# A change to a kernel

A Trainium2 kernel in Tile for eight cores. Each change is traced through the code before it is run; then its result is given, and at the end why.

## The inputs

From the reference program:

~~~python
D_MODEL = 2048
BATCH = 1
SEQ = 256
DEPTH = 1
GDN_HEADS = 8
GDN_DK = D_MODEL // 16
GDN_DV = D_MODEL // GDN_HEADS
GDN_QK = GDN_HEADS * GDN_DK
GDN_V = GDN_HEADS * GDN_DV
CONV_WIDTH = 4
RET_HEADS = 8
RET_DK = D_MODEL // 16
RET_DV = D_MODEL // RET_HEADS
RET_QK = RET_HEADS * RET_DK
RET_V = RET_HEADS * RET_DV
ROPE_BASE = 10000.0
CHUNK = 64
D_FF = ((8 * D_MODEL // 3 + 255) // 256) * 256
EPS = 1e-6
IN_SPLITS = (2 * GDN_QK + GDN_V, GDN_V, GDN_HEADS, GDN_HEADS,
             RET_QK, RET_QK, RET_V, RET_V, D_MODEL, D_MODEL)
N_IN = sum(IN_SPLITS)
kernel_name = "hybrid_gdn_retention_gated_merge"
_drawn_inputs = setup_float32
def setup_float32(seed: int = 0) -> dict:
    key = jax.random.key(0)
    ks = jax.random.split(key, 16)
    f32 = jnp.float32
    x = jax.random.normal(ks[0], (BATCH, SEQ, D_MODEL), f32)
    norm1_w = 1.0 + 0.02 * jax.random.normal(ks[1], (DEPTH, D_MODEL), f32)
    w_in = jax.random.normal(ks[2], (DEPTH, D_MODEL, N_IN), f32) * D_MODEL ** -0.5
    conv_w = jax.random.normal(ks[3], (DEPTH, CONV_WIDTH, 2 * GDN_QK + GDN_V), f32) * CONV_WIDTH ** -0.5
    a_log = jnp.log(jax.random.uniform(ks[4], (DEPTH, GDN_HEADS), f32, 1.0, 16.0))
    dt = jnp.exp(jax.random.uniform(ks[5], (DEPTH, GDN_HEADS), f32, float(np.log(1e-3)), float(np.log(1e-1))))
    dt_bias = dt + jnp.log(-jnp.expm1(-dt))
    gdn_norm_w = 1.0 + 0.02 * jax.random.normal(ks[6], (DEPTH, GDN_DV), f32)
    ret_norm_w = 1.0 + 0.02 * jax.random.normal(ks[7], (DEPTH, RET_V), f32)
    w_out = jax.random.normal(ks[8], (DEPTH, D_MODEL, D_MODEL), f32) * D_MODEL ** -0.5
    norm2_w = 1.0 + 0.02 * jax.random.normal(ks[9], (DEPTH, D_MODEL), f32)
    w_gate = jax.random.normal(ks[10], (DEPTH, D_MODEL, D_FF), f32) * D_MODEL ** -0.5
    w_up = jax.random.normal(ks[11], (DEPTH, D_MODEL, D_FF), f32) * D_MODEL ** -0.5
    w_down = jax.random.normal(ks[12], (DEPTH, D_FF, D_MODEL), f32) * D_FF ** -0.5
    norm_f_w = 1.0 + 0.02 * jax.random.normal(ks[13], (D_MODEL,), f32)
    return {"x": x, "norm1_w": norm1_w, "w_in": w_in, "conv_w": conv_w, "a_log": a_log,
            "dt_bias": dt_bias, "gdn_norm_w": gdn_norm_w, "ret_norm_w": ret_norm_w,
            "w_out": w_out, "norm2_w": norm2_w, "w_gate": w_gate, "w_up": w_up,
            "w_down": w_down, "norm_f_w": norm_f_w}
def setup_float32(seed=0):
    import zlib
    import numpy as np
    out = dict(_drawn_inputs(seed))
    spreads = {}
    factors = {'norm1_w': 3.097,
     'gdn_norm_w': 26.863,
     'ret_norm_w': 26.787,
     'norm2_w': 12.971,
     'norm_f_w': 7.703}
    for name, (base, spread) in spreads.items():
        noise = np.random.default_rng([zlib.crc32(name.encode()), seed]).standard_normal(out[name].shape)
        drawn = base * np.exp(spread * noise) if base else spread * noise
        out[name] = __import__('jax').numpy.asarray(drawn.astype(out[name].dtype))
    for name, factor in factors.items():
        out[name] = (out[name] * factor).astype(out[name].dtype)
    return out
def setup_inputs():
    return {k: jnp.asarray(v).astype(jnp.bfloat16) for k, v in setup_float32(0).items()}
~~~

## The kernel

This version passes the check below. Parts that the changes do not touch are left out, as marked.

~~~python
import heapq
from collections import deque
from contextlib import ExitStack, nullcontext
import numpy as np
import ml_dtypes
import concourse.bass as bass
import concourse.tile as tile
from concourse import mybir
BF = mybir.dt.bfloat16
F32 = mybir.dt.float32
A = mybir.AluOpType
AF = mybir.ActivationFunctionType
PE = mybir.EngineType.PE
CORES = ("core_a", "core_b", "hbm")
EPS = 1e-6
FLIGHT = 4
D = 2048
FF = 704
def input_shard_spec():
    col = (None, None, CORES)
    return {
        "w_out": col,
        "w_gate": col,
        "w_up": col,
        "w_down": col,
        "ret_norm_w": (None, CORES),
        "norm2_w": (None, CORES),
        "norm_f_w": (CORES,),
    }
# ... lines 30 to 32 left out
    lev = np.zeros((128, 128), np.float32)
# ... lines 34 to 37 left out
    small = np.concatenate([lev, lev.T], 1)
# ... lines 39 to 51 left out
class Pacer:
    def __init__(self):
        self.t = 0.0
        self.jobs = deque()
        self.due = []
        self.n = 0
    def at(self, delay, fn):
        self.n += 1
        heapq.heappush(self.due, (self.t + delay, self.n, fn))
    def _due(self):
        while self.due and self.due[0][0] <= self.t:
            heapq.heappop(self.due)[2]()
    def add(self, *jobs):
        self.jobs.extend(jobs)
    def step(self):
        self._due()
        while self.jobs:
            try:
                self.t += next(self.jobs[0])
                return True
            except StopIteration:
                self.jobs.popleft()
                self._due()
        return False
    def fill(self, ns):
        end = self.t + ns
        while self.t < end and self.step():
            pass
    def until(self, cond):
        while not cond():
            if not self.step():
                if cond() or not self.due:
                    break
                t, _, fn = heapq.heappop(self.due)
                self.t = max(self.t, t)
                fn()
def kernel(tc: tile.TileContext, ins: dict, outs: list) -> None:
# ... lines 89 to 96 left out
    V, S_, P_, T = nc.vector, nc.scalar, nc.gpsimd, nc.tensor
    pace = Pacer()
    with (
        tc.sbuf_pool(name="keep", bufs=1) as kp,
        tc.sbuf_pool(name="wpool", bufs=1) as wp,
        tc.sbuf_pool(name="work", bufs=1) as wk,
        tc.sbuf_pool(name="rot", bufs=2) as rt,
# ... lines 104 to 107 left out
    ):
        mixall = [kp.tile([128, 8, 256], BF, name=f"mixall{t}") for t in range(2)]
        hall = [kp.tile([128, 8, 256], BF, name=f"hall{t}") for t in range(2)]
        hss = [kp.tile([128, 8, 2], BF, name=f"hss{t}") for t in range(2)]
        wab = kp.tile([128, 8, 32], BF, name="wab")
        shared = mixall + hall + hss + [wab]
        with tc.collective(
            replica_groups=[list(range(8))], shared_outs=[s[:] for s in shared], sems=7
        ) as cc:
            def gather(idx, dst, src, cc=cc, ns=3000):
                inc = cc.remote_dma_broadcast_einops(
                    dst[:], src, remote_sem=cc.sems[idx], repeat="R p f -> S p R f"
                )
                cc.wait_inc(cc.sems[idx], inc, acquire=[dst[:]], expected_ns=ns)
            rows1 = wk.tile([16, 128], BF, name="rows1")
            ident_t = wk.tile([128, 128], BF, name="ident")
            V.memset(ident_t[:], 0.0)
            with tc.high_priority():
                P_.affine_select(
                    out=ident_t[:],
                    in_=ident_t[:],
# ... lines 129 to 134 left out
            ident = ident_t[:]
            xt = [wp.tile([128, D], BF, name=f"x{t}", offset=110592 + 4096 * t) for t in range(2)]
            sp_last = [None]
            def spq(dst, src):
                with tc.issue_after(sp_last[0].ins) if sp_last[0] else nullcontext():
                    sp_last[0] = nc.sync.dma_start(dst, src)
                return sp_last[0]
            def load_x(hf):
                for t in range(2):
                    (S_.dma_start if t > hf else spq)(
                        xt[t][:, hf * 1024 : (hf + 1) * 1024],
                        x[0, t * 128 : (t + 1) * 128, hf * 1024 : (hf + 1) * 1024],
                    )
            S_.dma_start(rows1[0:16, :], ins["norm1_w"][0, :].rearrange("(k c) -> k c", c=128))
            load_x(0)
            stream = []
            def bulk(dst, src, flight=4):
                d = spq(dst, src)
                if len(stream) >= flight:
                    tc.add_manual_dep(
# ... lines 155 to 162 left out
                return d
            pid = nc.partition_id()
            wc = wp.tile([128, 16, 768], BF, name="wc", offset=0)
            wt = wp.tile([128, 16, 1280], BF, name="wt", offset=24576)
            def load_in(dst, c0, off, n, ks=(0, 8), step=8):
                for k0 in ks:
                    bulk(
                        dst[:, k0 : k0 + step, c0 : c0 + n],
                        w_in[0, k0 * 128 : (k0 + step) * 128, bass.ds(off + pid * n, n)].rearrange(
                            "(k p) c -> p k c", p=128
                        ),
                    )
            load_in(wc, 256, 2048, 256, (0, 4), 4)
            wab_own = wk.tile([128, 2, 16], BF, name="wab_own")
            spq(
                wab_own[:],
                w_in[0, bass.ds(pid * 256, 256), 6144:6160].rearrange("(k p) c -> p k c", p=128),
            )
            alog_b = wk.tile([128, 2], BF, name="alog_b")
            P_.dma_start(alog_b[:, 1:2], ins["dt_bias"][0:1, bass.ds(pid, 1)].to_broadcast([128, 1]))
            P_.dma_start(alog_b[:, 0:1], ins["a_log"][0:1, bass.ds(pid, 1)].to_broadcast([128, 1]))
            gather(6, wab, wab_own[:].rearrange("p k c -> p (k c)"), ns=500)
            load_x(1)
            load_in(wc, 0, 1024, 128, (0, 4), 4)
            rows2 = wk.tile([4, 512], BF, name="rows2")
            for d0, c0, m in ((0, 1024, 128), (128, 0, 128), (256, 2048, 256)):
                P_.dma_start(rows2[:, d0 : d0 + m], ins["conv_w"][0, :, bass.ds(pid * m + c0, m)])
            load_in(wc, 0, 1024, 128, (8, 12), 4)
            small = wk.tile([128, 256], BF, name="small")
            spq(small[:], small_d[:, :])
            lev, levT = (small[:, 128 * i : 128 * i + 128] for i in range(2))
            load_in(wc, 256, 2048, 256, (8, 12), 4)
            load_in(wt, 0, 8208, 256)
            rotab = wk.tile([128, 769], BF, name="rotab")
# ... lines 197 to 199 left out
            load_in(wc, 640, 7184, 128)
            spq(rotab[:, 512:769], heads_d[bass.ds(pid, 1), :, :].rearrange("o p c -> p (o c)"))
            load_in(wt, 256, 4096, 256)
            gw = wk.tile([128, 256], BF, name="gw")
            rw = wk.tile([128, 256], BF, name="rw")
            rows3 = wk.tile([2, 128], BF, name="rows3")
            spq(gw[:], ins["gdn_norm_w"][0:1, :].to_broadcast([128, 256]))
            spq(rw[:], ins["ret_norm_w"][0:1, :].to_broadcast([128, 256]))
            spq(rows3[:], ins["norm2_w"][0, :].rearrange("(k c) -> k c", c=128))
            load_in(wt, 512, 12304, 256)
            load_in(wt, 768, 10256, 256)
            load_in(wt, 1024, 14352, 256)
            wo = wk.tile([128, 16, 256], BF, name="wo")
# ... lines 213 to 217 left out
            warm = wp.tile([128, 512], BF, name="warm", offset=118784)
            V.memset(warm[:], 0.0)
            warm_ps = pd.tile([128, 512], F32, name="dps")
            for _ in range(6):
                T.matmul(warm_ps[:], warm[:, 0:128], warm[:], start=True, stop=True)
            cst = wk.tile([128, 4], F32, name="cst")
            neghalf = cst[:, 0:2]
            P_.memset(neghalf, -0.5)
            P_.memset(cst[:, 2:3], 1.0)
            ones = wk.tile([128, 1], BF, name="ones")
            P_.memset(ones[:], 1.0)
            S_.preload_act_table_set("natural_log_exp_and_others")
            rk_i = [None]
            def rsqrt(out_, in_, n):
                rk_i[0] = P_.tensor_tensor(out_, in_, cst[:, 0:n], A.pow)
            cols1 = wk.tile([128, 16], F32, name="cols1")
            uT = wp.tile([128, 16, 256], BF, name="uT", offset=118784)
            st = wk.tile([128, 12], F32, name="st")
            ms, rs1, hr1 = st[:, 4:6], st[:, 6:8], st[:, 8:10]
            def xhalf(hf, t):
                half = xt[t][:, hf * 1024 : (hf + 1) * 1024]
                sq = wp.tile([128, 1024], BF, name=f"sq{hf}{t}", offset=65536 + 2048 * (2 * hf + t))
                acc = st[:, 2 * hf + t : 2 * hf + t + 1]
                ts = slice(t * 128, (t + 1) * 128)
                nv = 8 if hf else 5
                tp = pm.tile([128, nv, 128], BF, name="pmt")
                ta = pd.tile([128, 8 - nv, 128], BF, name="dps") if nv < 8 else None
                if hf + t == 0:
                    rows_ps = pm.tile([128, 16], BF, name="pmt")
                    T.transpose(rows_ps[:], rows1[0:16, :], ident[0:16, 0:16])
                    V.tensor_copy(cols1[:], rows_ps[:])
                for kk in range(8):
                    o_ = tp[:, kk, :] if kk < nv else ta[:, kk - nv, :]
                    T.transpose(o_, half[:, kk * 128 : (kk + 1) * 128], ident)
                ev = V.tensor_tensor(
                    uT[:, hf * 8 : hf * 8 + nv, ts],
                    tp[:],
                    cols1[:, hf * 8 : hf * 8 + nv].unsqueeze(2).to_broadcast([128, nv, 128]),
                    A.mult,
                )
                if hf == 0 and t:
                    with tc.issue_after(ev.ins):
                        V.tensor_tensor_reduce(sq[:], half, half, 1.0, 0.0, A.mult, A.add, acc)
                elif hf == 0:
                    S_.activation(sq[:], half, AF.Square, accum_out=acc)
                for kk in range(nv, 8):
                    k = hf * 8 + kk
                    last["ua"] = S_.activation(
                        uT[:, k, ts], ta[:, kk - nv, :], AF.Copy, scale=cols1[:, k : k + 1]
                    )
                if hf:
                    with tc.issue_after(last["ua"].ins):
                        last["sq"] = S_.activation(sq[:], half, AF.Square, accum_out=acc)
            last = {}
            xhalf(0, 0)
            xhalf(0, 1)
            def job_c(c0s, evacs):
                pss = [pd.tile([128, 256], F32, name="dps") for _ in c0s]
                for h4 in range(4):
                    for c0, ps in zip(c0s, pss):
                        for k in range(h4 * 4, h4 * 4 + 4):
                            T.matmul(
                                ps[:], wc[:, k, c0 : c0 + 128], uT[:, k, :], start=(k == 0), stop=(k == 15)
                            )
                            yield 131
                for ps, ev in zip(pss, evacs):
                    ev(ps)
            def job_t(t, c0, ev):
                ps = pd.tile([128, 256], F32, name="dps")
                for k in range(16):
                    T.matmul(
                        ps[:],
                        uT[:, k, t * 128 : (t + 1) * 128],
                        wt[:, k, c0 : c0 + 256],
                        start=(k == 0),
                        stop=(k == 15),
                    )
                    yield 131
                ev(ps)
            late = {}
            def ev_v(j):
                def f(ps):
                    late["v", j] = scaled(ps, last.get("X4", last["ksT"]) if j else last["kacc_i"])
                return f
            vjob = job_c([256, 384], [ev_v(0), ev_v(1)])
            for n, t in ((8, 0), (4, 1)):
                for _ in range(n):
                    next(vjob)
                xhalf(1, t)
            for _ in range(4):
                next(vjob)
            with tc.high_priority():
                V.tensor_tensor(ms, st[:, 0:2], st[:, 2:4], A.add)
                V.tensor_scalar(ms, ms, 1.0 / D, EPS, A.mult, A.add)
                rsqrt(rs1, ms, 2)
                V.tensor_scalar(hr1, rs1, 0.5, None, A.mult)
            def pair_of(src, n, name):
                hl = wk.tile([128, 2 * n], BF, name=name)
                V.tensor_copy(hl[:, 0:n], src)
                last["pair"] = V.tensor_tensor(hl[:, n : 2 * n], src, hl[:, 0:n], A.subtract)
                return hl
            def spread(ps, hl, n, c, rhs):
                for i in range(2):
                    col = hl[:, i * n + c : i * n + c + 1]
                    T.matmul(ps, col.to_broadcast([128, 128]), rhs, start=(i == 0), stop=(i == 1))
            with tc.high_priority():
                rs1_hl = pair_of(rs1, 2, "rs1hl")
            xo = wk.tile([128, 2, 256], BF, name="xo")
            for t in range(2):
                P_.tensor_copy(xo[:, t, :], xt[t][:, bass.ds(pid * 256, 256)])
            rrow = wk.tile([128, 256], F32, name="rrow")
            cols = wk.tile([128, 16], F32, name="cols")
            ksT = wk.tile([128, 256], BF, name="ksT")
            qsT = wk.tile([128, 256], BF, name="qsT")
            vsT = wk.tile([128, 2, 256], BF, name="vsT")
            def scaled(ps, after=None):
                pp = rt.tile([128, 256], F32, name="pp", bufs=3)
                with tc.high_priority(), tc.issue_after(after.ins) if after else nullcontext():
                    V.tensor_tensor(pp[:], ps[:], rrow[:], A.mult)
                return pp
            def conv(pp, r0, after=None):
                acc = rt.tile([128, 256], F32, name="cacc", bufs=3)
                w3 = cols[:, r0 + 3 : r0 + 4]
                if r0 and not after:
                    S_.activation(acc[:], pp[:], AF.Copy, scale=w3)
                else:
                    with tc.issue_after(after.ins) if after else nullcontext():
                        V.tensor_scalar(acc[:], pp[:], w3, None, A.mult)
                for j in range(1, 4):
                    w = cols[:, r0 + 3 - j : r0 + 4 - j]
                    with tc.issue_after(last["ghl"].ins) if j == 2 and not r0 else nullcontext():
                        i = V.scalar_tensor_tensor(
                            acc[:, j:256], pp[:, 0 : 256 - j], w, acc[:, j:256], A.mult, A.add
# ... lines 351 to 353 left out
                return acc
            def conv_silu(pp, r0, dst, after=None):
                acc = conv(pp, r0, after)
                with tc.issue_after(last["tab"].ins):
                    S_.activation(dst, acc[:], AF.Silu)
            def ev_k(ps):
                last["k_ps"] = ps
            def k_side(ps):
                rr_ps = pm.tile([128, 256], F32, name="pmt")
                for t in range(2):
                    spread(rr_ps[:, t * 128 : (t + 1) * 128], rs1_hl, 2, t, ident)
                with tc.high_priority():
                    last["rr"] = V.tensor_copy(rrow[:], rr_ps[:])
                    last["kpp"] = scaled(ps)
            def ev_q(ps):
                late["q"] = scaled(ps, last.get("X4"))
# ... lines 370 to 372 left out
            cv_ps = pm.tile([128, 16], BF, name="pmt")
# ... lines 374 to 377 left out
            ab_ps = pm.tile([128, 2, 16], F32, name="pmt")
            def ab_mm(t):
                for k in range(16):
                    T.matmul(
                        ab_ps[:, t, :],
                        uT[:, k, t * 128 : (t + 1) * 128],
                        wab[:, k // 2, (k % 2) * 16 : (k % 2 + 1) * 16],
                        start=(k == 0),
                        stop=(k == 15),
                    )
# ... lines 388 to 391 left out
            alog = wk.tile([128, 2], F32, name="alog")
            with tc.issue_after(last["sq"].ins):
                S_.copy(alog[:], alog_b[:])
            ab = wk.tile([128, 2, 2], F32, name="ab")
# ... lines 396 to 402 left out
            gs = wk.tile([128, 26], F32, name="gs")
# ... lines 404 to 423 left out
            th = wk.tile([128, 256], F32, name="th")
# ... lines 425 to 430 left out
            rot = [wk.tile([128, 256], BF, name=f"rot{s}") for s in range(2)]
            sc = wk.tile([128, 384], BF, name="sc")
            ready = set()
            pend = []
            def when(keys, fn):
                if all(k in ready for k in keys):
                    fn()
                else:
                    pend.append((keys, fn))
            at_t = {}
            def mark(key):
                ready.add(key)
                at_t[key] = pace.t
                for it in [p for p in pend if all(k in ready for k in p[0])]:
                    pend.remove(it)
                    it[1]()
            def ev_r(s):
                def f(ps):
                    raw = rt.tile([128, 256], BF, name="rraw", bufs=1)
                    hold = nullcontext() if s or "ZY" not in last else tc.issue_after(last["ZY"].ins)
                    with nullcontext() if s else tc.high_priority(), hold:
                        V.tensor_tensor(raw[:], ps[:], rrow[:], A.mult)
                    t1 = rt.tile([128, 256], BF, name="rt1", bufs=1)
                    P_.tensor_tensor(t1[:], raw[:], rotab[:, 0:256], A.mult)
                    t2 = rt.tile([128, 256], BF, name="rt2", bufs=2)
                    if s:
                        V.scalar_tensor_tensor(
                            t2[0:64, :], raw[64:128, :], -1.0, rotab[64:128, 256:512], A.mult, A.mult
                        )
                        V.tensor_tensor(t2[64:128, :], raw[0:64, :], rotab[0:64, 256:512], A.mult)
                        V.tensor_tensor(rot[s][:], t1[:], t2[:], A.add)
                    else:
                        P_.tensor_tensor(t2[0:64, :], raw[64:128, :], rotab[64:128, 256:512], A.mult)
                        P_.tensor_tensor(t2[64:128, :], raw[0:64, :], rotab[0:64, 256:512], A.mult)
                        P_.tensor_tensor(rot[s][0:64, :], t1[0:64, :], t2[0:64, :], A.subtract)
                        P_.tensor_tensor(rot[s][64:128, :], t1[64:128, :], t2[64:128, :], A.add)
                    ready.add(s)
                    if 0 in ready and 1 in ready:
                        pace.at(3900, scores)
                return f
            def scores():
                rq, rk_ = rot
                sc_ps = pm.tile([128, 384], F32, name="pmt")
                T.matmul(sc_ps[:, 0:256], rk_[:, 0:128], rq[:], start=True, stop=True)
                T.matmul(sc_ps[:, 256:384], rk_[:, 128:256], rq[:, 128:256], start=True, stop=True)
                V.tensor_tensor(sc[:, 0:256], sc_ps[:, 0:256], rotab[:, 512:768], A.mult)
                V.tensor_tensor(sc[:, 256:384], sc_ps[:, 256:384], rotab[:, 512:640], A.mult)
                ready.add("sc")
                for fn in waiting:
                    pace.at(2200, fn)
            waiting = []
            rv = [wk.tile([128, 256], BF, name=f"rv{t}") for t in range(2)]
            pb = [wk.tile([128, 256], BF, name=f"pb{t}") for t in range(2)]
            def ev_rv(t):
                def f(ps):
                    S_.activation(rv[t][:], ps[:], AF.Copy, scale=st[:, 6 + t : 7 + t])
                    if "sc" in ready:
                        pace.at(1500, lambda: ob(t))
                    elif t == 0:
                        waiting.append(lambda: ob(0))
                    else:
                        waiting.append(lambda: pace.at(5000, lambda: ob(1)))
                return f
            def ob(t):
                ob_ps = pm.tile([128, 256], F32, name="pmt")
# ... lines 496 to 500 left out
                with tc.high_priority() if t == 0 else nullcontext():
                    bst = rt.tile([128, 6], F32, name="bst")
                    V.bn_stats(bst[:], ob_ps[:])
                    mv = rt.tile([128, 4], F32, name="mv")
# ... lines 505 to 507 left out
                    obn = rt.tile([128, 256], BF, name="obn")
# ... lines 509 to 511 left out
            gt = [[wk.tile([128, 256], BF, name=f"gt{i}{t}") for i in range(4)] for t in range(2)]
            m1 = [wk.tile([128, 256], BF, name=f"m1{t}") for t in range(2)]
            def ev_g(t, i):
                def f(ps):
                    if i % 2 == 0:
                        S_.activation(gt[t][i][:], ps[:], AF.Silu, scale=st[:, 6 + t : 7 + t])
                    else:
                        S_.activation(gt[t][i][:], ps[:], AF.Tanh, scale=st[:, 8 + t : 9 + t])
                    if i == 1:
                        P_.tensor_tensor(m1[t][:], gt[t][0][:], gw[:], A.mult)
                        P_.tensor_tensor(gt[t][1][:], gt[t][1][:], m1[t][:], A.mult)
                        P_.tensor_tensor(m1[t][:], gt[t][1][:], m1[t][:], A.add)
                        mark(("m1", t))
                    if i == 3:
                        mx = rt.tile([128, 256], BF, name="mx")
                        def send():
                            mx_ps = pm.tile([128, 256], BF, name="pmt")
                            for j in range(2):
                                T.transpose(
                                    mx_ps[:, j * 128 : (j + 1) * 128], mx[:, j * 128 : (j + 1) * 128], ident
                                )
                            mxT = wk.tile([128, 256], BF, name=f"mxT{t}")
                            with tc.high_priority():
                                S_.copy(mxT[:], mx_ps[:])
                            gather(t, mixall[t], mxT[:])
                            pace.at((3400, 4500)[t], lambda: out_proj(t))
                        def mix():
                            with tc.high_priority():
                                V.scalar_tensor_tensor(
                                    gt[t][2][:], gt[t][3][:], 1.0, gt[t][2][:], A.add, A.mult
                                )
                                V.tensor_tensor(mx[:], gt[t][0][:], gt[t][2][:], A.add)
                            pace.at(max(at_t["ga", t] + 2300, at_t["pb", t] + 3100, pace.t + (1350, 1600)[t]) - pace.t, send)
                        when([("ga", t), ("sb", t)], mix)
                    if i == 2:
                        def gate_b():
                            with tc.high_priority() if t == 0 else nullcontext():
                                V.tensor_tensor(gt[t][2][:], gt[t][2][:], pb[t][:], A.mult)
                            mark(("sb", t))
                        when([("pb", t)], gate_b)
                return f
            h1 = [wk.tile([128, 2, 128], BF, name=f"h1_{t}") for t in range(2)]
            rs2 = [wk.tile([128, 128], F32, name=f"rs2_{t}") for t in range(2)]
            cols2 = wk.tile([128, 2], F32, name="cols2")
            xoT = wk.tile([128, 2, 256], BF, name="xoT")
            xc = wk.tile([128, 2, 256], F32, name="xc")
            def out_proj(t):
                ps = pd.tile([128, 2, 128], F32, name="dps")
# ... lines 560 to 569 left out
                hpay = wk.tile([128, 256], BF, name=f"hpay{t}")
                hsp = wk.tile([128, 2], BF, name=f"hsp{t}")
                for j in range(2):
# ... lines 573 to 579 left out
                    )
                gather(2 + t, hall[t], hpay[:])
                V.tensor_tensor(h1[t][:], ps[:], xoT[:, :, t * 128 : (t + 1) * 128], A.add)
                sq = rt.tile([128, 2, 128], BF, name="hsq")
                S_.activation(sq[:], h1[t][:], AF.Square)
                def send():
                    q_ps = pm.tile([128, 2], F32, name="pmt")
                    for j in range(2):
                        T.matmul(q_ps[:, j : j + 1], sq[:, j, :], ones[:], start=True, stop=True)
                    V.tensor_copy(hsp[:], q_ps[:])
                    gather(4 + t, hss[t], hsp[:])
                    ready.add(("hall", t))
                pace.at(1900, send)
            def rstd2(t):
                r2 = rt.tile([128, 4], F32, name="r2")
                V.reduce_sum(r2[:, 0:1], hss[t][:], axis=mybir.AxisListType.XY)
                V.tensor_scalar(r2[:, 1:2], r2[:, 0:1], 1.0 / D, EPS, A.mult, A.add)
                rsqrt(r2[:, 2:3], r2[:, 1:2], 1)
                hl = pair_of(r2[:, 2:3], 1, f"r2hl{t}")
                def f():
                    rp = pm.tile([128, 128], F32, name="pmt")
                    spread(rp[:], hl, 1, 0, ident)
                    V.tensor_copy(rs2[t][:], rp[:])
                return f
            pace.add(
                vjob,
                job_t(0, 0, ev_rv(0)),
                job_t(1, 0, ev_rv(1)),
                job_c([128], [ev_q]),
                job_c([512], [ev_r(0)]),
                job_c([640], [ev_r(1)]),
                job_t(0, 256, ev_g(0, 0)),
                job_t(0, 512, ev_g(0, 1)),
# ... lines 613 to 619 left out
            msl = wk.tile([128, 128], BF, name="msl")
            msl0 = wk.tile([128, 128], BF, name="msl0")
            muif = wk.tile([128, 128], BF, name="muif")
            P_.tensor_scalar(muif[:], levT, -1.0, None, A.is_ge)
            P_.tensor_scalar(msl[:], lev, 0.0, None, A.is_ge)
            P_.tensor_scalar(msl0[:], lev, 0.0, None, A.is_equal)
            mk = {l: wk.tile([128, 256], BF, name=f"mk{l}") for l in (1, 2, 3)}
            for l in mk:
                P_.tensor_scalar(mk[l][:], small[:, 0:256], float(l), None, A.is_equal)
            pace.fill(2900)
            g_ps = pm.tile([128, 258], F32, name="pmt")
            for t in range(2):
                spread(g_ps[:, t * 128 : (t + 1) * 128], g_hl, 2, t, muif[:])
            for i in range(2):
                T.matmul(
                    g_ps[:, 256:258], muif[:], g_hl[:, 2 * i : 2 * i + 2], start=(i == 0), stop=(i == 1)
                )
            gsb = wk.tile([128, 3], F32, name="gsb")
            dd = wp.tile([128, 256], F32, name="dd", offset=110592)
            lexp = wp.tile([128, 256], BF, name="lexp", offset=110592 + 2048)
            eg, ek = gs[:, 8:10], gs[:, 10:11]
            egrow = wk.tile([128, 128], BF, name="egrow")
            lm = wk.tile([128, 2, 128], BF, name="lm")
            lm0 = wk.tile([128, 2, 128], BF, name="lm0")
            lmT = wk.tile([128, 2, 128], BF, name="lmT")
            with tc.high_priority(), tc.issue_after(tab1.ins):
                V.tensor_scalar(gsb[:, 0:2], g_ps[:, 256:258], -1.0, None, A.mult)
                V.tensor_copy(gsb[:, 2:3], g_ps[:, 127:128])
                for t in range(2):
# ... lines 649 to 660 left out
                V.tensor_tensor(
                    lm0[:],
                    lexp[:].rearrange("p (t c) -> p t c", t=2),
                    msl0[:].unsqueeze(1).to_broadcast([128, 2, 128]),
                    A.mult,
                )
            with ExitStack() as es:
                for i in exps + [last["tanh_k"]]:
                    es.enter_context(tc.issue_after(i.ins))
                last["tab"] = S_.preload_act_table_set("silu_and_others")
            ss_ps = pm.tile([128, 2], F32, name="pmt")
            pace.fill(1500)
            kk_ps = pm.tile([128, 2, 128], F32, name="pmt")
            for t in range(2):
                ts = slice(t * 128, (t + 1) * 128)
                T.matmul(kk_ps[:, t, :], ksT[:, ts], ksT[:, ts], start=True, stop=True)
            with tc.high_priority():
                sqk = rt.tile([128, 256], BF, name="sqk")
# ... lines 679 to 684 left out
            attT = wk.tile([128, 2, 128], BF, name="attT")
            qgB = wk.tile([128, 128], BF, name="qgB")
            qe = wk.tile([128, 2], F32, name="qe")
            def lm_side():
                lt_ps = pm.tile([128, 2, 128], BF, name="pmt")
                for t in range(2):
                    T.transpose(lt_ps[:, t, :], lm[:, t, :], ident)
                V.tensor_tensor(lmT[:], lt_ps[:], ident.unsqueeze(1).to_broadcast([128, 2, 128]), A.add)
            def q_side():
                qk_ps = pm.tile([128, 2, 128], F32, name="pmt")
# ... lines 695 to 699 left out
                sqq = rt.tile([128, 256], BF, name="sqk")
                P_.tensor_tensor(sqq[:], qsT[:], qsT[:], A.mult)
                def norm():
                    qs_ps = pm.tile([128, 2], F32, name="pmt")
                    for t in range(2):
                        T.matmul(
                            qs_ps[:, t : t + 1], sqq[:, t * 128 : (t + 1) * 128], ones[:], start=True, stop=True
                        )
                    V.tensor_scalar(qe[:], qs_ps[:], EPS, 4.0 * 128.0 * EPS, A.add, A.mult)
# ... lines 709 to 711 left out
            with tc.high_priority():
# ... lines 713 to 715 left out
                an = wk.tile([128, 2, 128], BF, name="an")
                P = wk.tile([128, 2, 128], BF, name="P")
# ... lines 718 to 733 left out
            wfb = wk.tile([128, 256], BF, name="wfb")
# ... lines 735 to 743 left out
            pt_ps = pm.tile([128, 2, 128], BF, name="pmt")
            for t in range(2):
                T.transpose(pt_ps[:, t, :], P[:, t, :], ident)
            PT = wk.tile([128, 2, 128], BF, name="PT")
# ... lines 748 to 750 left out
            ant = wk.tile([128, 2, 128], BF, name="ant")
            def ant_side():
                ant_ps = pm.tile([128, 2, 128], BF, name="pmt")
                for t in range(2):
                    T.transpose(ant_ps[:, t, :], an[:, t, :], ident)
                with tc.high_priority():
                    S_.copy(ant[:], ant_ps[:])
                for l in range(1, 4):
                    level(l, False)
                    level(l, True)
                cl[4] = an
            pace.at(1750, ant_side)
            def level(l, tr):
                c = wp.tile(
# ... lines 765 to 777 left out
            def mm2(ps, o, lhs, rhs):
                for t in range(2):
                    T.matmul(ps[:, o + t, :], lhs[:, t, :], rhs[:, t, :], start=True, stop=True)
                pace.t += 130
            def pair():
                return (
                    pg.tile([128, 4, 128], F32, name="gX"),
                    pg.tile([128, 4, 128], F32, name="gY"),
                )
            kSc = wk.tile([128, 128], BF, name="kSc")
            bv = [wk.tile([128, 256], BF, name=f"bv{t}") for t in range(2)]
            def v_side(t):
                v_ps = pm.tile([128, 256], BF, name="pmt")
                for j in range(2):
                    T.transpose(
                        v_ps[:, j * 128 : (j + 1) * 128], vsT[:, j, t * 128 : (t + 1) * 128], ident
                    )
                S_.activation(bv[t][:], v_ps[:], AF.Copy, scale=br[:, t : t + 1])
                if t:
                    return
                kt_ps = pm.tile([128, 128], BF, name="pmt")
                T.transpose(kt_ps[:], ksT[:, 0:128], ident)
                S_.activation(kSc[:], kt_ps[:], AF.Copy, scale=ek)
            def conv_q():
                conv_silu(late["q"], 4, qsT[:])
                pace.at(3500, q_side)
            def conv_v(j):
                conv_silu(late["v", j], 8 + 4 * j, vsT[:, j, :], None if j else last["an"])
                if j:
                    pace.at(3700, lambda: v_side(0))
                    pace.at(5200, lambda: v_side(1))
# ... lines 809 to 813 left out
            with tc.high_priority():
                P2 = wk.tile([128, 2, 128], BF, name="P2")
                P2T = wk.tile([128, 2, 128], BF, name="P2T")
                V.tensor_copy(P2[:], gx[:, 0:2, :])
                S_.copy(P2T[:], gy[:, 0:2, :])
                X = rt.tile([128, 2, 128], BF, name="X")
                Y = rt.tile([128, 2, 128], BF, name="Y")
# ... lines 821 to 829 left out
            with tc.high_priority():
                P4 = wk.tile([128, 2, 128], BF, name="P4")
                P4T = wk.tile([128, 2, 128], BF, name="P4T")
                X2 = rt.tile([128, 2, 128], BF, name="X")
                Y2 = rt.tile([128, 2, 128], BF, name="Y")
# ... lines 835 to 839 left out
                X, Y = X2, Y2
            pace.fill(1300)
            with tc.high_priority():
# ... lines 843 to 845 left out
                X2 = rt.tile([128, 2, 128], BF, name="X")
                Y2 = rt.tile([128, 2, 128], BF, name="Y")
                V.tensor_tensor(Y2[:], gy[:, 0:2, :], Y[:], A.add)
                V.tensor_tensor(X2[:], gx[:, 0:2, :], X[:], A.add)
                X, Y = X2, Y2
            for l in range(1, 5):
# ... lines 852 to 854 left out
                with tc.high_priority():
                    gx, gy = pair()
                    ZY = rt.tile([128, 2, 128], BF, name="ZY")
                    mm2(gy, 0, cl[l], Y)
                    last["ZY"] = V.tensor_copy(ZY[:], gy[:, 0:2, :])
                    ZX = rt.tile([128, 2, 128], BF, name="ZX")
# ... lines 861 to 863 left out
                with tc.high_priority():
                    gx, gy = pair()
                    mm2(gy, 0, X, ZY)
                    Y2 = rt.tile([128, 2, 128], BF, name="Y")
                    V.tensor_tensor(Y2[:], gy[:, 0:2, :], Y[:], A.add)
                    mm2(gx, 0, Y, ZX)
                    X2 = rt.tile([128, 2, 128], BF, name="X")
                    V.tensor_tensor(X2[:], gx[:, 0:2, :], X[:], A.add)
                    X, Y = X2, Y2
                convs[l - 1]()
            with tc.high_priority():
                gx, gy = pair()
                ZY = rt.tile([64, 2, 64], BF, name="Z4", bufs=1)
# ... lines 877 to 892 left out
            u_ps = pm.tile([128, 256], F32, name="pmt")
            T.matmul(u_ps[:], Y[:, 0, :], bv[0][:], start=True, stop=True)
            uA = wk.tile([128, 256], BF, name="uA")
            with tc.high_priority():
                S_.copy(uA[:], u_ps[:])
            ra = wk.tile([128, 4], F32, name="ra")
            def oa_post(t, o_ps):
                junk = rt.tile([128, 256], BF, name="junk", bufs=1)
# ... lines 901 to 904 left out
                def gate():
                    with tc.high_priority(), tc.issue_after(last["rB"].ins):
                        V.scalar_tensor_tensor(
                            gt[t][0][:], o_ps, ra[:, 2 + t : 3 + t], m1[t][:], A.mult, A.mult
                        )
                    mark(("ga", t))
# ... lines 911 to 914 left out
            s_ps = pm.tile([128, 256], F32, name="pmt")
            T.matmul(s_ps[:], kSc[:], uA[:], start=True, stop=True)
            oa_post(0, o_pss[0])
            St = wk.tile([128, 256], BF, name="S")
# ... lines 919 to 921 left out
            ks_ps = pm.tile([128, 256], F32, name="pmt")
            T.matmul(ks_ps[:], ksT[:, 128:256], St[:], start=True, stop=True)
            rB = wk.tile([128, 256], BF, name="rB")
# ... lines 925 to 929 left out
            ub_ps = pm.tile([128, 256], F32, name="pmt")
            T.matmul(ub_ps[:], Y[:, 1, :], rB[:], start=True, stop=True)
            uB = wk.tile([128, 256], BF, name="uB")
# ... lines 933 to 938 left out
            wgu = wp.tile([128, 16, 2, FF], BF, name="wgu", offset=65536)
            w5 = wp.tile([128, 16, 128], BF, name="w5", offset=110592)
# ... lines 941 to 949 left out
            wd = wp.tile([128, 8, 5, 256], BF, name="wd", offset=0)
            wdp = wp.tile([128, 4, 256], BF, name="wdp", offset=20480)
            def load_wd():
                wdv = ins["w_down"][0].rearrange("(r f) c -> r f c", r=8)
                for r in range(8):
                    bulk(wd[:, r, 0:3, :], wdv[r, 0:384, :].rearrange("(m p) c -> p m c", p=128), 10)
                    bulk(wd[:, r, 3:5, :], wdv[r, 448:704, :].rearrange("(m p) c -> p m c", p=128), 10)
                wdo = wdv[:, 384:448, :].rearrange("(j two) f c -> two f j c", two=2)
                for o in range(2):
                    bulk(wdp[64 * o : 64 * o + 64, :, :], wdo[o], 10)
                bulk(wfb[:], ins["norm_f_w"][:].rearrange("(o c) -> o c", o=1).to_broadcast([128, 256]), 4)
            def own_cols():
                xo_ps = pm.tile([128, 2, 256], BF, name="pmt")
# ... lines 963 to 968 left out
                c2_ps = pm.tile([128, 2], BF, name="pmt")
# ... lines 970 to 976 left out
            apay = [wp.tile([128, 6, 128], BF, name=f"apay{t}", offset=118784 + 1536 * t) for t in range(2)]
            fpt = [wp.tile([128, 256], BF, name=f"fp{t}", offset=121856 + 512 * t) for t in range(2)]
            half = wk.tile([128, 1], F32, name="half")
            with tc.issue_after(last["eps", 0].ins):
                V.tensor_copy(half[:], rotab[:, 768:769])
            def job_pair(t, m0, m1):
                jobs = [job_gu(t, m0), job_gu(t, m1)]
                for n in (16, 12, 4):
                    for j in jobs:
                        for _ in range(n):
                            yield next(j)
                for j in jobs:
                    for c in j:
                        yield c
            def job_gu(t, m):
                n = 2 if m < 5 else 1
                ps = pd.tile([128, n, 128], F32, name="dps")
# ... lines 994 to 1004 left out
                def ev():
                    rsb = rs2[t][:].unsqueeze(1).to_broadcast([128, n, 128])
                    gu = rt.tile([128, n, 128], BF, name=f"gu{n}")
                    V.tensor_tensor(gu[:], ps[:], rsb, A.mult)
                    sg = rt.tile([128, 128], BF, name="sg")
# ... lines 1010 to 1017 left out
                    else:
                        u2 = rt.tile([128, 128], BF, name="u2", bufs=1)
# ... lines 1020 to 1031 left out
                def ev0():
                    rs_mm[t]()
                    ev()
                    mark(("rs", t))
# ... lines 1036 to 1048 left out
        aall = [wp.tile([128, 2, 8, 384], BF, name=f"aall{t}", offset=24576 + 12288 * t) for t in range(2)]
        fall = [wp.tile([128, 8, 256], BF, name=f"fall{t}", offset=49152 + 4096 * t) for t in range(2)]
        fsa = [wk.tile([128, 8, 2], F32, name=f"fsa{t}") for t in range(2)]
        with tc.collective(
            replica_groups=[list(range(8))], shared_outs=[s[:] for s in aall + fall + fsa], sems=10
        ) as cc2:
            def gather_a(i):
                t, h = divmod(i, 2)
                dst = aall[t][:, h]
                inc = cc2.remote_dma_broadcast_einops(
                    dst,
                    apay[t][:, 3 * h : 3 * h + 3, :].rearrange("p m t -> p (m t)"),
                    remote_sem=cc2.sems[i],
                    repeat="R p f -> S p R f",
                )
                cc2.wait_inc(cc2.sems[i], inc, acquire=[dst], expected_ns=4000)
# ... lines 1065 to 1072 left out
            epsc = wk.tile([128, 1], F32, name="epsc")
# ... lines 1074 to 1076 left out
            fss = [wk.tile([128, 2], F32, name=f"fs{t}") for t in range(2)]
            rf = [wk.tile([128, 3], F32, name=f"rf{t}") for t in range(2)]
            def gather_s(t):
                inc = cc2.remote_dma_broadcast_einops(
                    fsa[t][:], fss[t][:], remote_sem=cc2.sems[8 + t], repeat="R p f -> S p R f"
                )
                cc2.wait_inc(cc2.sems[8 + t], inc, acquire=[fsa[t][:]], expected_ns=2000)
            cut = (0, 192, 256)
            def gather_y(t, j):
                dst = fall[t][:, :, cut[j] : cut[j + 1]]
                inc = cc2.remote_dma_broadcast_einops(
                    dst,
                    fpt[t][:, cut[j] : cut[j + 1]],
                    remote_sem=cc2.sems[4 + 2 * t + j],
                    repeat="R p f -> S p R f",
                )
                cc2.wait_inc(cc2.sems[4 + 2 * t + j], inc, acquire=[dst], expected_ns=3000)
            def down(t):
                am = wp.tile([128, 4, 128], BF, name=f"am{t}", offset=123008 + 1024 * t)
                ao = aall[t][:, 1, :, 256:384].rearrange("p (j two) f -> p j two f", two=2)
                V.tensor_tensor(am[:], ao[:, :, 0, :], ao[:, :, 1, :], A.add)
                def half_y(j):
                    cs = slice(cut[j], cut[j + 1])
                    y = pd.tile([128, cut[j + 1] - cut[j]], F32, name="dps")
# ... lines 1101 to 1125 left out
                    js = rt.tile([128, 256], BF, name="junk", bufs=1)
# ... lines 1127 to 1132 left out
            def final(t):
                fs = rf[t]
                V.reduce_sum(fs[:, 0:1], fsa[t][:], axis=mybir.AxisListType.XY)
                S_.activation(fs[:, 1:2], fs[:, 0:1], AF.Sqrt, scale=1.0 / D, bias=epsc[:])
                V.reciprocal(fs[:, 2:3], fs[:, 1:2])
                fin = wp.tile([128, 8, 256], BF, name=f"fin{t}", offset=110592 + 4096 * t)
                ov = out[0, t * 128 : (t + 1) * 128, :].rearrange("p (r c) -> p r c", r=8)
                for q, lo, hi in ((nc.sync, 0, 2), (S_, 2, 4), (nc.sync, 4, 8)):
                    V.tensor_scalar(fin[:, lo:hi, :], fall[t][:, lo:hi, :], fs[:, 2:3], None, A.mult)
                    q.dma_start(ov[:, lo:hi, :], fin[:, lo:hi, :])
# ... lines 1143 to 1154 left out
~~~

## The check

Each version is built for the chip and then run in the instruction-level simulator with its race detector on. The run must end, and the outputs must be finite and agree with the reference within bounds. A version can fail by a data race, a semaphore race, a deadlock, NaN or inf, wrong values, a read of memory that it has not written, or a refusal by the build. The simulator fills memory that was never written with NaN and refuses most reads of bytes that still belong to an earlier tile. Tile gives a tile its slot at its first write; tiles of one tag take their slots in the order in which the code first writes them, while other ready work may be reordered; a deadlock over slots is found when the kernel is built.

## Change 1, to the kernel above

~~~diff
--- before.py
+++ after.py
@@ -121,7 +121,12 @@
                 cc.wait_inc(cc.sems[idx], inc, acquire=[dst[:]], expected_ns=ns)
             rows1 = wk.tile([16, 128], BF, name="rows1")
             ident_t = wk.tile([128, 128], BF, name="ident")
+            warm = wp.tile([128, 512], BF, name="warm", offset=118784)
+            V.memset(warm[:], 0.0)
             V.memset(ident_t[:], 0.0)
+            cst = wk.tile([128, 4], F32, name="cst")
+            neghalf = cst[:, 0:2]
+            ones = wk.tile([128, 1], BF, name="ones")
             with tc.high_priority():
                 P_.affine_select(
                     out=ident_t[:],
@@ -132,6 +137,8 @@
                     pattern=[[-1, 128]],
                     channel_multiplier=1,
                 )
+                P_.memset(neghalf, -0.5)
+                P_.memset(ones[:], 1.0)
             ident = ident_t[:]
             xt = [wp.tile([128, D], BF, name=f"x{t}", offset=110592 + 4096 * t) for t in range(2)]
             sp_last = [None]
@@ -181,12 +188,13 @@
             alog_b = wk.tile([128, 2], BF, name="alog_b")
             P_.dma_start(alog_b[:, 1:2], ins["dt_bias"][0:1, bass.ds(pid, 1)].to_broadcast([128, 1]))
             P_.dma_start(alog_b[:, 0:1], ins["a_log"][0:1, bass.ds(pid, 1)].to_broadcast([128, 1]))
-            gather(6, wab, wab_own[:].rearrange("p k c -> p (k c)"), ns=500)
             load_x(1)
             load_in(wc, 0, 1024, 128, (0, 4), 4)
             rows2 = wk.tile([4, 512], BF, name="rows2")
             for d0, c0, m in ((0, 1024, 128), (128, 0, 128), (256, 2048, 256)):
-                P_.dma_start(rows2[:, d0 : d0 + m], ins["conv_w"][0, :, bass.ds(pid * m + c0, m)])
+                rows2_i = P_.dma_start(rows2[:, d0 : d0 + m], ins["conv_w"][0, :, bass.ds(pid * m + c0, m)])
+            with tc.issue_after(rows2_i.ins):
+                gather(6, wab, wab_own[:].rearrange("p k c -> p (k c)"), ns=500)
             load_in(wc, 0, 1024, 128, (8, 12), 4)
             small = wk.tile([128, 256], BF, name="small")
             spq(small[:], small_d[:, :])
@@ -215,17 +223,9 @@
                     wo[:, k0 : k0 + 8, :],
                     ins["w_out"][0, k0 * 128 : (k0 + 8) * 128, :].rearrange("(k p) c -> p k c", p=128),
                 )
-            warm = wp.tile([128, 512], BF, name="warm", offset=118784)
-            V.memset(warm[:], 0.0)
             warm_ps = pd.tile([128, 512], F32, name="dps")
             for _ in range(6):
                 T.matmul(warm_ps[:], warm[:, 0:128], warm[:], start=True, stop=True)
-            cst = wk.tile([128, 4], F32, name="cst")
-            neghalf = cst[:, 0:2]
-            P_.memset(neghalf, -0.5)
-            P_.memset(cst[:, 2:3], 1.0)
-            ones = wk.tile([128, 1], BF, name="ones")
-            P_.memset(ones[:], 1.0)
             S_.preload_act_table_set("natural_log_exp_and_others")
             rk_i = [None]
             def rsqrt(out_, in_, n):
@@ -249,12 +249,13 @@
                 for kk in range(8):
                     o_ = tp[:, kk, :] if kk < nv else ta[:, kk - nv, :]
                     T.transpose(o_, half[:, kk * 128 : (kk + 1) * 128], ident)
-                ev = V.tensor_tensor(
-                    uT[:, hf * 8 : hf * 8 + nv, ts],
-                    tp[:],
-                    cols1[:, hf * 8 : hf * 8 + nv].unsqueeze(2).to_broadcast([128, nv, 128]),
-                    A.mult,
-                )
+                for a, b in ((0, 2), (2, nv)) if nv < 8 else ((0, nv),):
+                    ev = V.tensor_tensor(
+                        uT[:, hf * 8 + a : hf * 8 + b, ts],
+                        tp[:, a:b, :],
+                        cols1[:, hf * 8 + a : hf * 8 + b].unsqueeze(2).to_broadcast([128, b - a, 128]),
+                        A.mult,
+                    )
                 if hf == 0 and t:
                     with tc.issue_after(ev.ins):
                         V.tensor_tensor_reduce(sq[:], half, half, 1.0, 0.0, A.mult, A.add, acc)
@@ -271,11 +272,11 @@
             last = {}
             xhalf(0, 0)
             xhalf(0, 1)
-            def job_c(c0s, evacs):
+            def job_c(c0s, evacs, groups=(0, 4, 8, 12, 16)):
                 pss = [pd.tile([128, 256], F32, name="dps") for _ in c0s]
-                for h4 in range(4):
+                for ka, kb in zip(groups, groups[1:]):
                     for c0, ps in zip(c0s, pss):
-                        for k in range(h4 * 4, h4 * 4 + 4):
+                        for k in range(ka, kb):
                             T.matmul(
                                 ps[:], wc[:, k, c0 : c0 + 128], uT[:, k, :], start=(k == 0), stop=(k == 15)
                             )
@@ -299,13 +300,11 @@
                 def f(ps):
                     late["v", j] = scaled(ps, last.get("X4", last["ksT"]) if j else last["kacc_i"])
                 return f
-            vjob = job_c([256, 384], [ev_v(0), ev_v(1)])
-            for n, t in ((8, 0), (4, 1)):
+            vjob = job_c([256, 384], [ev_v(0), ev_v(1)], (0, 2, 5, 8, 12, 16))
+            for n, t in ((10, 0), (6, 1)):
                 for _ in range(n):
                     next(vjob)
                 xhalf(1, t)
-            for _ in range(4):
-                next(vjob)
             with tc.high_priority():
                 V.tensor_tensor(ms, st[:, 0:2], st[:, 2:4], A.add)
                 V.tensor_scalar(ms, ms, 1.0 / D, EPS, A.mult, A.add)
@@ -620,12 +619,15 @@
             msl = wk.tile([128, 128], BF, name="msl")
             msl0 = wk.tile([128, 128], BF, name="msl0")
             muif = wk.tile([128, 128], BF, name="muif")
-            P_.tensor_scalar(muif[:], levT, -1.0, None, A.is_ge)
-            P_.tensor_scalar(msl[:], lev, 0.0, None, A.is_ge)
-            P_.tensor_scalar(msl0[:], lev, 0.0, None, A.is_equal)
+            with tc.issue_after(rk_i[0].ins):
+                mask_i = P_.tensor_scalar(muif[:], levT, -1.0, None, A.is_ge)
+            with tc.issue_after(mask_i.ins):
+                P_.tensor_scalar(msl0[:], lev, 0.0, None, A.is_equal)
+                P_.tensor_scalar(msl[:], lev, 0.0, None, A.is_ge)
             mk = {l: wk.tile([128, 256], BF, name=f"mk{l}") for l in (1, 2, 3)}
             for l in mk:
-                P_.tensor_scalar(mk[l][:], small[:, 0:256], float(l), None, A.is_equal)
+                with tc.issue_after(mask_i.ins):
+                    P_.tensor_scalar(mk[l][:], small[:, 0:256], float(l), None, A.is_equal)
             pace.fill(2900)
             g_ps = pm.tile([128, 258], F32, name="pmt")
             for t in range(2):
~~~

### Trace

1. The hunks, in order.
   - Hunk 1: `warm` (wp, offset 118784), its memset, `cst` and `ones` are created before `V.memset(ident_t[:], 0.0)`.
   - Hunk 2: `P_.memset(neghalf, -0.5)` and `P_.memset(ones[:], 1.0)` join the `affine_select` under `high_priority`.
   - Hunk 3: `gather(6, wab, ...)` moves behind the three `rows2` loads, in `issue_after(rows2_i.ins)`. It touches `cc.sems[6]`, `wab` and `wab_own`.
   - Hunk 4: the old place of these definitions goes, and with it `P_.memset(cst[:, 2:3], 1.0)`.
   - Hunk 5: the evacuation of `tp` to `uT` splits into (0,2) and (2,nv) when nv is 5.
   - Hunks 6 and 7: `job_c` takes `groups`; `vjob` uses (0, 2, 5, 8, 12, 16) and steps 10 and 6 instead of 8, 4 and 4.
   - Hunk 8: ordering edges on the Pool masks `muif`, `msl0`, `msl` and `mk`, with `msl` and `msl0` swapped.

2. Bytes of `warm`. It holds 512 × 2 = 1024 bytes per partition, [118784, 119808). `xt` covers 110592 to 118784, so the ends touch without overlap. `wc` is [0, 24576), `wt` is 24576 + 16 × 1280 × 2 = 65536 at its end, and `sq` occupies [65536, 73728). The only printed tile over `warm` in this phase is `uT`, [118784, 126976). Its first write is the `tensor_tensor` in `xhalf(0, 0)`, traced after the six matmuls that read `warm`. The earlier memset lengthens the life of `warm` only at its front, where no printed tile owns those bytes. Tile supplies the release wait before `uT` takes them.

3. Early constants. `neghalf` is `cst[:, 0:2]`. `rsqrt` reads `cst[:, 0:n]`, and the printed calls have n = 2 (`rsqrt(rs1, ms, 2)`) and n = 1 (`rsqrt(r2[:, 2:3], r2[:, 1:2], 1)`). Both stay inside the written columns. `ones` is read by the norm matmuls long after. These are SBUF memsets on Pool, so no PSUM operand appears on that engine. The neighbouring `affine_select` touches only `ident_t`, whose V memset still precedes it in the trace.

4. Is the removed `cst[:, 2:3]` still read? No printed line names that column: every printed use of `cst` is `neghalf` or `cst[:, 0:n]`. `epsc` and `half` are separate tiles. Some scalar preparation around `ab` and `gs` is left out, so a hidden reader is not excluded by the page; no printed line supports one either. This remains a residual risk, not a finding.

5. The moved gather. Does the edge close a cycle? `rows2_i` is the third `P_.dma_start` of `conv_w`, and it depends only on an input tensor and the fresh `rows2`. `wab_own` is loaded by an earlier `spq`. The new edge runs from the gather's Pool instructions back to a load traced earlier, and the load does not need `wab`. The receiving wait is traced inside `gather`: `cc.wait_inc(cc.sems[idx], inc, acquire=[dst[:]], ...)`. The increment and wait on semaphore 6 therefore keep their pair, and indices 0 to 5 stay with the other gathers. The first reader of `wab` is `ab_mm`, traced after the gather, with `acquire` naming that tile. All eight cores trace the same order, and the ready signals are exempt from `issue_after`, so no peer waits on the edge. `wab_own` keeps its writer and its reader.

6. The split evacuation. For hf = 0, nv = 5, the conditional gives pairs (0,2) and (2,5); for hf = 1, nv = 8, it gives only (0,8). Shapes are `uT[:, 0:2, ts]`, `tp[:, 0:2, :]` and `cols1[:, 0:2]` broadcast to [128, 2, 128], then 3 in the middle dimension. All five columns are written once. Columns 5 to 7 still come from `ta` through ScalarE, `range(nv, 8)`. Each operation has one PSUM tensor input; `cols1` is in SBUF.

7. Can the first V read collide with the transposes of columns 2 to 4? `tp` is 5 × 128 × 2 = 1280 bytes, one bank, and the Trainium skill (PSUM) warns that TensorE writing and VectorE reading one bank and quadrant raises an error. All eight `T.transpose` calls are traced before either V operation, and Tile orders any same-bank pair of two engines within one tensor. The first V operation thus waits for columns 2 to 4 as well. The two V operations write disjoint parts of `uT`. `ev` then names the second, and `issue_after(ev.ins)` for the reduce remains a backward edge.

8. `vjob` by hand. Group 0..2 with two column starts yields 4 matmuls, 2..5 yields 6, 5..8 yields 6, 8..12 yields 8 and 12..16 yields 8: total 32. The first 10 `next` calls emit k = 0 to 4 for both banks. Those k come from V writes in `xhalf(0, 0)` and `xhalf(0, 1)`, so `uT[:, k, :]` has both 128-column halves. After `xhalf(1, 0)`, 6 calls emit k = 5, 6, 7, written by ScalarE in hf = 0. After `xhalf(1, 1)`, 16 matmuls remain for the pacer, as many as it was left before (there 8 + 4 + 4 = 16 were stepped ahead of it, the last 4 after `xhalf(1, 1)`). They are k = 8 to 15, first issued by the pacer, with both halves traced.

9. Accumulation and slots. `start=(k == 0)` and `stop=(k == 15)` each occur once per column start, in ascending k. The two `ps` tiles are 1024 bytes, each padded to its own bank, so the interleaved groups do not clear each other's bits. First writes under `dps` remain `warm_ps`, two `ta`, then the two `ps`; under `pmt` the order is also unchanged. Of `uT`, matmuls k = 0 to 4 need only V evacuations already traced, and the earlier uses of the `dps` slots that the two `ps` take are traced too, so holding `xhalf(1, 0)` back by two matmuls adds no slot cycle.

10. The Pool masks. `rk_i[0]` is set when `rsqrt(rs1, ms, 2)` runs, so it is not `None`. `rsqrt` reads `ms` and `cst`, neither of which depends on the masks. `mask_i` is the `muif` instruction, and the other five masks point back at it. Are all written before being read? `muif` is read by the later `spread(g_ps...)`, `msl0` by the later `lm0` product. Data dependencies cover both, and the swap of `msl` and `msl0` concerns distinct tiles. NoSync edges on one Pool queue carry no data here, so the missing ordering between Q7 cores is not relied on.

11. Weighing. The riskiest new access is the V read of `tp[:, 0:2, :]` in a bank whose other columns TensorE writes. It is closed by the transpose loop standing wholly before it, together with same-bank ordering. The dropped `cst[:, 2:3]` has no printed reader and stays the only open doubt. The forecast is a pass.

Verdict before the run: it passes the check (chance of passing: 84 in 100).

### Result

The version read memory that it had not written, or went out of bounds.

~~~text
concourse.bass_interp.WorkerFailure: Worker process crashed during simulation: 1 (exit code 1), 2 (exit code 1), 3 (exit code 1), 5 (exit code 1), 6 (exit code 1), 7 (exit code 1), 8 (exit code 1)
Worker 1 raised RuntimeError: Attempt to read data for sbuf tensor cst_132 (id: 16) accessed memory that's uninitialized
(The other workers' errors are in this exception's `raised`, and on stderr.)
~~~

## Trying a fix

Step 4 of the trace named this fault as its open doubt. The message's `cst_132` on worker 1 is the tile `cst`, and the hunk that moved its memsets dropped `P_.memset(cst[:, 2:3], 1.0)`. A left-out line likely still reads column 2, so that write has to come back.

~~~diff
--- before.py
+++ after.py
@@ -139,4 +139,5 @@
                 )
                 P_.memset(neghalf, -0.5)
+                P_.memset(cst[:, 2:3], 1.0)
                 P_.memset(ones[:], 1.0)
             ident = ident_t[:]
~~~

Columns 0 and 1 hold -0.5 and column 2 holds 1.0 again, the same three columns as in the passing version, written before any reader in the trace. Column 3 was unwritten there too. The added Pool memset takes no slot and touches no other tile. The remaining risk is a second fault behind the refused read, chiefly in the moved gather or the mask edges; traced, both hold, so a pass is likely. Chance of passing: 88 in 100.

The patched version passed the check.

The pass confirms that the lost write to column 2 was the only fault the check met. It cures the fault and gives up no part of the change; the memset only joins the two moved ones. That a left-out line reads the column was a guess, which the run bears out without showing the line. No hunk was tested alone, and the patched version was not run on a chip.

## Why change 1 failed

The rule that decides the case: an SBUF tile holds nothing defined until something writes it, column by column, and the simulator fills bytes that were never written with NaN and refuses most reads of them, as it did this one. Before the change, the block behind the warm-up matmuls wrote columns 0 to 2, which protected the reader.

On a chip. Nothing would stop the read. The column would hold whatever bytes the SBUF held there before, and the instruction would use them in place of 1.0. Harm follows from the code, since a constant operand is lost; how far the outputs would move is not run.

The trace in hindsight. Step 4 went wrong. It asked the right question, "Is the removed `cst[:, 2:3]` still read?", noted that a hidden reader was possible, then set it down as "a residual risk, not a finding", and step 11 forecast a pass.

It treated the absence of a printed reader as near proof of no reader. The printed code weighed the other way. The passing kernel writes 1.0 on purpose into a column that no printed `rsqrt` call takes, and the diff moves the two memsets beside it while dropping that one with no replacement. No hunk deletes a use of column 2, so whatever used it before the change still does.

Step 3's claim that both calls "stay inside the written columns" holds for the printed `rsqrt` calls and says nothing of column 2. Step 1 recorded the loss correctly, but it misplaced two lines: in the diff only `warm` and its memset come before `V.memset(ident_t[:], 0.0)`, while `cst` and `ones` are created after it. This does no harm, since a tile takes its slot at its first write.

Step 5 goes too far with "no peer waits on the edge": the readers of `wab` on each core wait for the count from all eight senders, so they also wait for a send held behind that edge. No cycle follows, because the `rows2` load needs nothing from a peer. Step 8's count of 10 + 6 + 16 = 32 matmuls holds.

To carry over. When a change moves a block of initialising writes, match every removed write to an added one column by column. If one is missing and the diff removes no reader, count it as a likely uninitialized read even when the reader is not in view.
